# A change to a kernel

A Trainium2 kernel in raw Bass. Each change is traced through the code before it is run; then its result is given, and at the end why.

## The inputs

From the reference program:

~~~python
D_MODEL = 1024
BATCH = 1
SEQ = 256
DEPTH = 2
CTX_LEN = 256
GRID_W = 64
HEAD_DIM = 64
N_GROUPS = 4
GROUP_W = D_MODEL // N_GROUPS
MIX_W = N_GROUPS * GROUP_W
HEADS_PER_GROUP = GROUP_W // HEAD_DIM
CHUNK = 128
DIFF_D = HEAD_DIM // 2
NA_ROWS = 8
NA_COLS = 16
NA_QCOLS = 16
NA_KCOLS = 32
N_EXPERTS = 16
EXPERT_FF = D_MODEL
CAPACITY_FACTOR = 2
ROPE_BASE = 10000.0
EPS = 1e-6
DIFF_Q_BLOCK = 128
A_END = 2 * GROUP_W
B_END = A_END + GROUP_W
C_END = B_END + 3 * GROUP_W
IN_W = C_END + 3 * GROUP_W
N_MIXERS = 2
N_LRU_LAYERS = (DEPTH + 1) // 2
N_POOL_LAYERS = DEPTH // 2
D_FF = 11 * D_MODEL // 4
D_RNN = 5 * D_MODEL // 4
LRU_HEADS = 16
LRU_HEAD_DIM = D_RNN // LRU_HEADS
CONV_WIDTH = 4
LRU_C = 8.0
POOL_WINDOWS = (2, 4, 8, 16)
POOL_GROUPS = len(POOL_WINDOWS)
POOL_GROUP_DIM = D_MODEL // POOL_GROUPS
PLE_DIM = 256
RMS_EPS = 1e-6
_drawn_inputs = setup_inputs
def setup_inputs(seed=0):
    out = dict(first_inputs(seed))
    for name, value in second_inputs(seed + 1).items():
        if name != "x":
            out[name + "_2"] = value
    return out
def setup_inputs(seed=0):
    import zlib
    import numpy as np
    out = dict(_drawn_inputs(seed))
    spreads = {}
    factors = {'norm1_g': 5.895,
     'norm2_g': 5.801,
     'head_out_g': 4.436,
     'sgu_b': 199.858,
     'diff_qn_g': 8.0,
     'diff_kn_g': 8.0,
     'diff_lambda': 3.467,
     'na_qn_g': 8.0,
     'na_kn_g': 8.0,
     'na_rpb': 8.0,
     'lru_conv_b_2': 167.872,
     'lru_b_a_2': 200.0,
     'lru_b_x_2': 200.0,
     'pool_b_2': 56.217,
     'ple_norm_2': 194.432,
     'ffn1_norm_2': 8.0,
     'mix_norm_2': 5.462,
     'lru_w_a_2': 41.592,
     'lru_w_x_2': 23.392,
     'lru_a_param_2': 37.936,
     'pool_scale_2': 6.268,
     'ffn2_norm_2': 8.0,
     'lru_w_in_2': 8.0,
     'lru_conv_w_2': 8.0,
     'lru_w_out_2': 8.0,
     'ple_w_gate_2': 2.841}
    for name, (base, spread) in spreads.items():
        noise = np.random.default_rng([zlib.crc32(name.encode()), seed]).standard_normal(out[name].shape)
        drawn = base * np.exp(spread * noise) if base else spread * noise
        out[name] = jnp.asarray(drawn.astype(out[name].dtype))
    for name, factor in factors.items():
        out[name] = (out[name] * factor).astype(out[name].dtype)
    return out
~~~

## The kernel

This version passes the check below. Parts that the changes do not touch are left out, as marked.

~~~python
from contextlib import ExitStack
import math
import numpy as np
import concourse.bass as bass
from concourse import mybir
F32 = mybir.dt.float32
F32R = mybir.dt.float32r
BF16 = mybir.dt.bfloat16
ALU = mybir.AluOpType
ACT = mybir.ActivationFunctionType
AX = mybir.AxisListType.X
P = 128
D = 1024
KT = D // P
# ... lines 15 to 23 left out
EXPERTS = 16
# ... lines 25 to 30 left out
LRU_HEAD = D_RNN // 16
# ... lines 32 to 39 left out
SLOT = 4096
# ... lines 41 to 49 left out
ATT = {"cs_d": 2 * P, "cos_n": 2 * N, "sin_n": 2 * N, "no_bias": N}
# ... lines 51 to 62 left out
def lru_pairs():
    out = []
    for o in range(RT):
        first = o * P // LRU_HEAD * LRU_HEAD
        last = (o * P + P - 1) // LRU_HEAD * LRU_HEAD + LRU_HEAD - 1
        out += [(o, k) for k in range(first // P, last // P + 1)]
    return out
PAIRS = lru_pairs()
COUNTS = {
# ... lines 72 to 80 left out
    "h_turned": 8, "h_tok": 8,
# ... lines 82 to 102 left out
def build(nc, dram, out_t):
    ctx = ExitStack()
    with ctx:
# ... lines 106 to 108 left out
        def sem(name):
            if name not in sems:
                sems[name] = ctx.enter_context(nc.semaphore(name))
            return sems[name]
        def large(stack, suffix, dt):
            return [stack.enter_context(nc.sbuf_tensor(name + suffix, shape, dt)) for name, shape in (
                ("ring", [P, 4, SLOT]), ("ring_top", [P, SLOTS - 4, SLOT]), ("h_buf", [P, KT, 2 * N]), ("arena", [P, 16384]))]
        with ExitStack() as first:
            ring, ring_top, h_buf, arena = large(first, "", F32)
# ... lines 118 to 125 left out
        cond = sb("cond", [P, KT, 32])
# ... lines 127 to 137 left out
        ps = ctx.enter_context(nc.psum_tensor("ps", [P, 8, 512], F32))
        def part(lo, hi):
            return arena[:, lo:hi]
# ... lines 141 to 162 left out
        def ada_rows(step):
            return h_flat[:, 3584:4096] if step == 5 else part(15872, 16384)
# ... lines 165 to 186 left out
        def h_tok(l, t):
# ... lines 188 to 192 left out
            return at.rearrange("p (s g t) -> p s g t", g=4, t=N)
        def one_hot(e):
            at = 1536 + 4 * CAP * (e % 2)
            return part(at, at + 4 * CAP).rearrange("p (t s) -> p t s", t=4)
# ... lines 197 to 203 stand in the diff
            ("experts", 1, 10): [part(8192, 10240), part(4096, 6144)],
        }
        hid_exp, hid_exp_t = h_flat[:, 2048:2560], h_flat[:, 2560:3072]
        h_lead, h_rest = h_buf_r[:, :, 0:N], h_buf_r[:, :, N:2 * N]
# ... lines 208 to 266 left out
        PLAIN, HALVED = (1, 0), (1, SLOT)
        for l in range(LAYERS):
            if l == 0:
                stream(("ada", 0), *[PLAIN] * 4)
            stream(("w_in", l), HALVED, HALVED, HALVED, (2, SLOT), (1, KT * GROUP))
            if l == 0:
                for step in range(1, 5):
                    stream(("ada", step), *[PLAIN] * 4)
            stream(("w_out", l), HALVED, HALVED)
            if l == 0:
                stream(("ada", 5), *[PLAIN] * 4)
# ... lines 278 to 297 left out
        parts_of = [2 if n >= chunk_at["ffn", 0] and f else 1 for n, f in enumerate(halved)]
        for l in range(LAYERS):
            for c in range(2):
                parts_of[chunk_at["w_in", l] + c] = 2
        parts_of[chunk_at["w_out", 1] + 1] = 2
        for l in range(LAYERS):
            for c in range(3, 6):
                parts_of[expert_chunk(l, EXPERTS - 1) + c] = 2
        steps_of = list(parts_of)
# ... lines 307 to 334 left out
        def loaded(eng, n, j=0):
# ... lines 336 to 340 left out
            same = [m for m in range(n + 1) if slot_of[m] == slot_of[n] and j < parts_of[m]]
# ... lines 342 to 344 left out
        def halve_lead(act, n, j=None):
            for i in range(steps_of[n]) if j is None else (j,):
                loaded(act, n, i * parts_of[n] // steps_of[n])
                act.wait_ge(weights_used, rest_free[n])
                at = piece(n, i)
                act.activation(halves(n)[0][:, at], slot(n)[:, at], ACT.Copy).then_inc(sem("chunk_lead"), 1)
# ... lines 351 to 362 left out
        def _(sp):
# ... lines 364 to 376 left out
            def tables(n):
# ... lines 378 to 382 left out
                first = ATT["cs_d"]
                sp.dma_start(att[:, 0:first], dram["att"][:, 0:first]).then_inc(sem("cs_loaded"), 16)
                sp.dma_start(att[:, first:ATT_W], dram["att"][:, first:ATT_W]).then_inc(sem("att_loaded"), 16)
# ... lines 386 to 393 left out
            def load(n, name, width, lo=0, first=True, pieces=None):
                at = read_to.get(name, 0)
                if first and slot_free[n]:
                    sp.wait_ge(weights_used, slot_free[n])
                tables(n)
                width //= parts_of[n]
                pieces = range(parts_of[n]) if pieces is None else pieces
# ... lines 401 to 407 left out
            def load_home(name, l, c, array, at, pieces=None):
                src = dram[array][at:at + P * SLOT].rearrange("(p n) -> p n", p=P)
                homes = HOMES[name, l, c]
                width = SLOT // len(homes)
                for j in range(len(homes)) if pieces is None else pieces:
                    cols_ = src[:, width * j:width * j + width]
                    if len(homes[j].shape) == 3:
                        cols_ = cols_.rearrange("p (k t) -> p k t", k=KT)
                    sp.dma_start(homes[j], cols_).then_inc(sem("homes_loaded"), 16)
            def load_expert_home(l, c, pieces=None):
                e, which = divmod(c, 6)
                load_home("experts", l, c, ("exp_gate", "exp_up", "exp_down")[which // 2],
                          P * SLOT * (2 * (EXPERTS * l + e) + which % 2), pieces)
            def ada(step):
                first = read_to.get("ada_w", 0)
                for j in range(4):
                    if chunk_at["ada", step] + j in home_of:
                        read_to["ada_w"] += P * SLOT
                    else:
                        load(chunk_at["ada", step] + j, "ada_w", SLOT)
# ... lines 428 to 434 stand in the diff
                    load(n + c, "ffn_w", SLOT)
                for d in range(KT):
                    load(n + PAIRED + d, "ffn_w", FT * P)
            for l in range(LAYERS):
                n = chunk_at["w_in", l]
                if l == 0:
                    a = chunk_at["ada", 0]
                    load(n, "w_in", SLOT, pieces=(0,))
                    for i in range(2):
                        load(a + i, "ada_w", SLOT)
                    load(n, "w_in", SLOT, pieces=(1,))
                    for i in range(2, 4):
                        load(a + i, "ada_w", SLOT)
                    later_tables()
                else:
                    load(n, "w_in", SLOT)
                for i in range(1, 3):
                    load(n + i, "w_in", SLOT)
                head_tables(l)
                load(n + 3, "w_in", KT * GROUP)
                load(n + 3, "w_in", KT * GROUP, lo=KT * GROUP, first=False)
                load(n + 4, "w_in", KT * GROUP)
                if l == 0:
                    for step in range(1, 5):
                        ada(step)
                for i in range(2):
                    load(chunk_at["w_out", l] + i, "w_out", SLOT)
                if l == 0:
                    for step in range(5, 6):
                        ada(step)
                for e in range(EXPERTS):
                    for c in range(6):
# ... lines 467 to 476 left out
                        if expert_chunk(l, e) + c in home_of:
                            read_to[name] = read_to.get(name, 0) + P * SLOT
                        else:
                            load(expert_chunk(l, e) + c, name, SLOT)
                    if l and e == EARLY_PLE:
                        load(chunk_at["ple_proj", 0], "ple_w", 2 * D + 2 * N)
            for l in range(LAYERS):
                ffn(2 * l)
                if l == 0:
                    n = chunk_at["lru", 0]
                    for first, branch in ((n, D_RNN), (n + 5, 0)):
                        for i in range(0, RT, 4):
                            load(first + i // 4, "lru_w", D * min(4, RT - i))
# ... lines 490 to 500 left out
                load(n, "ple_w", SLOT)
                load(n + 1, "ple_w", SLOT)
# ... lines 503 to 555 left out
            pe.matmul(out, mean_w, squares(i)[:, KT - 1, :], start=False, stop=True).then_inc(sem("norm_mean"), 1)
# ... lines 557 to 567 left out
            act.wait_ge(sem("norm_mean"), i + 1)
            act.activation(rs[:, 0:width], ps[:, mean_bank(i), 0:width], ACT.Sqrt, bias=eps_col[:, 0:1]).then_inc(sem("norm_std"), 1)
# ... lines 570 to 573 left out
                .then_inc(sem("norm_std" if stream else "latent_mean_and_std"), 1)
        def square(act, i, d):
            act.activation(squares(i)[:, d, :], x_res[:, d, 0:N], ACT.Square).then_inc(sem("norm_squares"), 1)
        def lead(act, d, gain):
            act.activation(h_lead[:, d, :], x_res[:, d, 0:N], ACT.Copy, scale=gain(d)).then_inc(sem("norm_led"), 1)
# ... lines 579 to 605 left out
        def first_lead(act, s, half):
            for k in range(KT // 2 * half, KT // 2 * half + KT // 2):
                act.wait_ge(sem("norm_scaled"), first_order(s, k) + 1)
                act.activation(in_lead[:, k, N * s:N * s + N], in_exact[:, k, N * s:N * s + N], ACT.Copy)\
# ... lines 610 to 646 left out
                    dve.wait_ge(sem("norm_std"), i + 1)
# ... lines 648 to 656 left out
        def norm_dve(dve, link, i, rs, gain):
            width = norms[i][0]
            dve.wait_ge(sem("norm_std"), i + 1)
            link(dve.reciprocal(rs[:, 0:width], rs[:, 0:width]))
            norm_tiles(dve, i, rs, gain, range(KT))
        def tokens_of(l, j):
            s, which, a = j // 4, j // 2 % 2, j % 2
            return (which + s) % 2, 2 * s + a, (4, 5, 6, 1, 2, 3, 1, 2)[j]
        def turned_first(l):
            return 6 if l == 0 else 4
        def norm_tiles(dve, i, rs, gain, tiles):
            for k in tiles:
                for s in range(norms[i][1]):
                    lo = s * N
                    dve.scalar_tensor_tensor(h_buf[:, k, lo:lo + N], x_res[:, k, lo:lo + N], gain(k, s),
                                             rs[:, lo:lo + N], ALU.mult, ALU.mult).then_inc(sem("norm_scaled"), 1)
        def norm_tile(eng, i, k):
# ... lines 674 to 696 left out
        def _(pe):
# ... lines 698 to 708 left out
            def stay_busy(bank, times):
                one = zeros[:, :]
                four = bass.AP(one.tensor, one.offset, [list(one.ap[0]), [0, 4], list(one.ap[1])])
                for _ in range(times):
                    pe.matmul(ps[:, bank, :], one, four, start=True, stop=True, skip_group_check=True)
# ... lines 714 to 725 left out
            def ada_products(step, pieces=range(KT // 2)):
                n = chunk_at["ada", step]
                if 0 in pieces:
                    pe.wait_ge(sem("cond_ready"), 2)
                    pe.wait_ge(sem("ada_mod"), step + 1)
                for k in (2 * i + half for i in pieces for half in range(2)):
                    if k % 2 == 0:
                        chunk(n + k // 2)
                    for j in range(4):
                        at = 2048 * (k % 2) + 512 * j
                        c = n + k // 2
                        w = HOMES[home_of[c]][k % 2][:, 512 * j:512 * j + 512] if c in home_of else slot(c)[:, at:at + 512]
                        mm = pe.matmul(ps[32 * j:32 * j + 32, 7, :], cond[:, k, :], w, start=k == 0, stop=k == KT - 1)
                        if k == 0 and j == 0:
                            release(mm)
                    if k % 2:
                        mm.then_inc(weights_used, 1)
            def first_ada_products(half, c):
                n = chunk_at["ada", 0] + 2 * half + c
# ... lines 745 to 747 left out
                for k in range(KT // 2 * c, KT // 2 * c + KT // 2):
                    for j in range(4):
                        at = 1024 * (k % 4) + 256 * j
                        mm = pe.matmul(ps[32 * j:32 * j + 32, 7, 256 * half:256 * half + 256], cond[:, k, :],
                                       slot(n)[:, at:at + 256], start=k == 0, stop=k == KT - 1)
                mm.then_inc(weights_used, 1)
            def first_ada_turn(half):
                pe.wait_ge(sem("ada_rows"), half + 1)
                for b in range(2):
                    own = slice(256 * half + P * b, 256 * half + P * b + P)
                    mm = pe.transpose(ps[:, 6, own], ada_rows(0)[:, own], ident)
                mm.then_inc(sem("ada_turned"), 1)
            def ada_turn(step):
                pe.wait_ge(sem("ada_rows"), step + 2)
                for b in range(4):
                    mm = pe.transpose(ps[:, 7, P * b:P * b + P], ada_rows(step)[:, P * b:P * b + P], ident)
                mm.then_inc(sem("ada_turned"), 1)
            def projection(l):
# ... lines 766 to 806 left out
                while j < len(jobs):
# ... lines 808 to 813 left out
                    for k in range(KT):
                        if t == 0 and k * parts_of[base + c] % KT == 0:
                            halved_chunk(base + c, k * parts_of[base + c] // KT)
# ... lines 817 to 837 left out
            def fourier_tokens(l, s):
# ... lines 839 to 844 left out
                for nt in range(2):
                    step = 0
                    for a in range(2):
                        for w, table in enumerate((cos_n, sin_n)):
                            mm = pe.matmul(ps[:, fourier_bank(l, s), N * nt:N * nt + N], table[:, a, P * nt:P * nt + P],
                                           uv(l)[:, 2 * s + a, :, w, :], start=step == 0, stop=step == 3)
                            step += 1
# ... lines 852 to 861 left out
            def turn_qk(l, which, blocks):
                src = (qk_c, qk_d)[which]
                if which == 0:
                    for engine in ("act", "dve"):
                        pe.wait_ge(sem(f"proj_read_{engine}"), sum(j[4] == engine for j in proj_jobs(l)) + before(f"proj_read_{engine}", l))
                pe.wait_ge(sem("qk_ready"), which + 1 + before("qk_ready", l))
# ... lines 868 to 873 left out
            def attention_c(l):
# ... lines 875 to 895 left out
                for u, (q, h) in enumerate(todo):
# ... lines 897 to 908 left out
                    elif u + 3 == len(todo):
                        pe.wait_ge(sem("c_exp"), 2 * len(todo) + before("c_exp", l))
                        turn_qk(l, 1, (0, 2))
                    elif u + 2 == len(todo):
# ... lines 913 to 938 left out
            def attention_d(l):
                todo = units(l)
                d_scores(l, 1)
                if l == 0:
                    pe.wait_ge(sem("c_out"), 4)
                    ada_products(2)
# ... lines 945 to 952 left out
                for u, (q, h) in enumerate(todo):
                    if u + 2 < len(todo):
                        d_scores(l, u + 2)
                    if l == 0 and u == 0:
                        ada_turn(2)
                    if l == 0 and u in ADA_UNITS:
                        i = ADA_UNITS.index(u)
                        ada_products(3 + i // 4, (i % 4,))
                    if l == 0 and u in (6, 13):
                        ada_turn(3 if u == 6 else 4)
# ... lines 963 to 974 left out
            def merge(l):
                tiles = 4 if l == 0 else 2
                width = P * tiles
                if l:
                    stay_busy(5, 5)
# ... lines 980 to 993 left out
                for k in range(KT):
                    if k % 2 == 0:
                        if l and k == 2:
                            stay_busy(5, 2)
# ... lines 998 to 1010 left out
                for d in range(2, KT):
                    if d >= 6:
                        pe.wait_ge(sem("mix_added"), d - 5 + before("mix_added", l))
                    for k in range(KT):
                        if d == 4 and k * parts_of[n + 1] % KT == 0:
                            halved_chunk(n + 1, k * parts_of[n + 1] // KT)
# ... lines 1017 to 1058 left out
            def turn_tokens(l, j):
                half, t, bank = tokens_of(l, j)
                for k in range(4):
                    mm = pe.transpose(ps[:, bank, P * k:P * k + P], x_res[:, 4 * half + k, P * t:P * t + P], ident)
                mm.then_inc(sem("h_turned"), 1)
# ... lines 1064 to 1071 left out
                mm.then_inc(sem("norm_mean"), 1)
            def route(l):
                tiles = 4 if l == 0 else 2
                streams = tiles // 2
                rows_ = 48 if l == 0 else 16
                token_logits(l, 1)
# ... lines 1078 to 1098 stand in the diff
                for a in range(2):
                    mm = pe.transpose(ps[:, 0, 48 * a:48 * a + rows_], slot_id[0:rows_, P * a:P * a + P],
# ... lines 1101 to 1114 stand in the diff
                if e:
                    pe.wait_ge(sem("exp_silu"), e + before("exp_silu", l))
                for s in range(streams):
                    if s and e:
                        pe.wait_ge(sem("exp_hid"), e + before("exp_hid", l))
                    for a in range(2):
                        for q in range(4):
                            mm = pe.matmul(ps[CAP * q:CAP * q + CAP, s, 0:N], one_hot(e)[:, 2 * s + a, :],
                                           h_tok(l, 2 * s + a)[:, N * q:N * q + N], start=a == 0, stop=a == 1)
                    mm.then_inc(sem("picked"), 1)
            def pick_turns(l, e):
                streams = 2 if l == 0 else 1
                for s in range(streams):
                    pe.wait_ge(sem("picked_copied"), streams * e + s + 1 + before("picked_copied", l))
                    for b in range(2):
                        mm = pe.transpose(ps[:, TURN_BANKS[s], P * b:P * b + P], picked_tok[:, s, b, :], ident)
                    mm.then_inc(sem("picked_turned"), 1)
# ... lines 1132 to 1154 left out
            def expert_product(out, stationary, c, at, width, start, stop):
# ... lines 1156 to 1159 left out
                homes = HOMES[home_of[c]]
                j, at = divmod(at, SLOT // len(homes))
                if len(homes[j].shape) == 2:
                    return pe.matmul(out, stationary, homes[j][:, at:at + width], start=start, stop=stop)
# ... lines 1164 to 1169 stand in the diff
                width, blocks = column_groups(l)
                hid_t = hid_exp_t[:, 0:P * blocks].rearrange("p (b q m) -> p b q m", b=blocks, m=m)
                for e in range(EXPERTS):
                    g, j = divmod(e, 4)
# ... lines 1174 to 1176 left out
                    for which in range(2):
                        for k in range(KT):
                            c = n + 2 * which + k // 4
                            if k % 4 * parts_of[c] % 4 == 0:
                                loaded(pe, c, k % 4 // 2)
                            if k == 0 and which == 0 and e:
                                pe.wait_ge(sem("exp_silu"), e + before("exp_silu", l))
                            if k == 0 and which == 1 and e:
                                pe.wait_ge(sem("exp_hid"), e + before("exp_hid", l))
                            for q in range(D // width):
                                mm = expert_product(ps[q * m:q * m + m, which, 0:width], xe[:, k, :], c,
# ... lines 1188 to 1193 stand in the diff
                            spread_group(l, 0)
                    if j == 0 and g:
                        scatter_group(l, g - 1)
                    if e + 1 < EXPERTS:
# ... lines 1198 to 1205 left out
                    for k in range(KT):
                        c = n + 4 + k // 4
                        if k % 4 * parts_of[c] % 4 == 0:
                            loaded(pe, c, k % 4 // 2)
                        for q in range(D // width):
                            mm = expert_product(ps[q * m:q * m + m, 3, 0:width], hid_t[:, k % blocks, k // blocks, :], c,
# ... lines 1212 to 1217 stand in the diff
                        early_ple()
                scatter_group(l, 3)
            def early_ple():
                w = slot(chunk_at["ple_proj", 0])
# ... lines 1222 to 1232 left out
            def ffn(i, norm):
# ... lines 1234 to 1236 left out
                elif i == 1:
                    pe.wait_ge(sem("lru_added"), 4)
                elif i == 2:
                    pe.wait_ge(sem("ple_proj_copied"), 4)
                else:
                    pe.wait_ge(sem("norm_std"), POOL_NORM + 1)
# ... lines 1243 to 1257 left out
                                pe.wait_ge(sem("norm_std"), norm + 1)
# ... lines 1259 to 1310 left out
                mm.then_inc(sem("norm_mean"), 1)
            def lru(norm):
# ... lines 1313 to 1326 left out
                        pe.wait_ge(sem("norm_std"), norm + 1)
# ... lines 1328 to 1340 left out
                def gate_out(o, which):
                    return ps[:, 3 + o % 4, N * which:N * which + N]
                def own_tile(o):
# ... lines 1344 to 1347 left out
                    for which in range(2):
                        mm = pe.matmul(gate_out(o, which), slot(n + 3 + which)[:, at:at + P], l_x[:, o, :],
                                       start=which == 0, stop=False, skip_group_check=True)
                        release(mm)
                    return mm
                def shared_head(o, which):
                    upper, lower = (P * PAIRS.index(pair) for pair in ((o, o + 1), (o + 1, o)))
                    w = slot(n + 3 + which)
                    mm = pe.matmul(gate_out(o, which)[P // 2:P], w[:, upper + P // 2:upper + P], l_x[:, o + 1, :],
                                   start=False, stop=True, skip_group_check=True)
                    under = pe.matmul(gate_out(o + 1, which)[0:P // 2], w[:, lower:lower + P // 2], l_x[:, o, :],
# ... lines 1359 to 1361 left out
                for o in range(RT):
                    if o + 1 < RT:
                        mm = own_tile(o + 1)
                    if (o, o + 1) in PAIRS:
                        for which in range(2):
                            mm, under = shared_head(o, which)
# ... lines 1368 to 1386 left out
                stay_busy(1, 9)
# ... lines 1388 to 1400 left out
            def pooling():
                window = slot(chunk_at["pool", 0])[:, KT * GROUP:]
                stay_busy(3, 6)
# ... lines 1404 to 1455 left out
            stay_busy(5, 38)
            pe.wait_ge(sem("setup_loaded"), 16 * 4)
            for l in range(LAYERS):
                norm_pe(pe, release, 2 * l)
                if l == 0:
                    first_ada_products(0, 0)
                    stay_busy(5, 6)
                    first_ada_products(0, 1)
                    stay_busy(5, 2)
                    first_ada_turn(0)
                    stay_busy(5, 9)
                else:
                    stay_busy(6, 4)
# ... lines 1469 to 1473 left out
                if l == 0:
                    ada_products(1)
                fourier_channels(l)
                if l == 0:
                    ada_turn(1)
# ... lines 1479 to 1494 left out
            stay_busy(7, 3)
            for j, d in enumerate(PLE_ORDER):
                pe.wait_ge(sem("norm_squares"), KT * LAST_NORM + j + 1)
                mm = pe.matmul(ps[:, mean_bank(LAST_NORM), 0:N], mean_w, squares(LAST_NORM)[:, d, :], start=j == 0, stop=j == KT - 1)
                if j == 4:
                    stay_busy(7, 4)
            mm.then_inc(sem("norm_mean"), 1)
        @block.scalar
        def _(act):
            count = [0]
            def link(ins):
                count[0] += 1
                ins.then_inc(sem("act_chain"), 1)
                act.wait_ge(sem("act_chain"), count[0])
            def ada_group(step):
                act.wait_ge(weights_used, chunk_at["ada", step] + 4)
                act.activation(ada_rows(step), ps[:, 7, :], ACT.Copy).then_inc(sem("ada_rows"), 1)
            def first_ada(half):
                act.wait_ge(weights_used, chunk_at["ada", 0] + 2 * half + 2)
                own = slice(256 * half, 256 * half + 256)
                act.activation(ada_rows(0)[:, own], ps[:, 7, own], ACT.Copy).then_inc(sem("ada_rows"), 1)
            def projection(l, chunks, tiles=range(4)):
                for j, (c, t, lo, width, engine) in enumerate(proj_jobs(l)):
# ... lines 1518 to 1522 left out
                    elif c < 2:
                        ins = act.activation((qk_c, qk_d)[c][:, t, lo:lo + width], ps[:, j % 6, 0:width], ACT.Copy)
                    else:
                        tokens = 2 * N if l == 0 else N
                        ins = act.activation(fourier_in[:, t, 0:tokens], ps[:, j % 6, 0:tokens], ACT.Copy)
# ... lines 1528 to 1531 left out
            def qk_stats(l):
# ... lines 1533 to 1543 left out
                for w in range(2):
                    act.activation(dst[:, :, w, :], src[:, :, 1 - w, :], ACT.Copy).then_inc(sem("c_swapped"), 1)
# ... lines 1546 to 1553 left out
            def read_fourier_uv(l):
                for t in range(4 if l == 0 else 2):
# ... lines 1556 to 1558 left out
                    act.activation(uv_flat(l)[:, t, :], ps[:, uv_bank(l, t), :], ACT.Copy).then_inc(sem("uv_ready"), 1)
            def read_qk_t(l, which, blocks):
                for b in blocks:
                    act.wait_ge(sem("qk_turned"), (b + 1 if which == 0 else 5 + D_TURNS.index(b)) + before("qk_turned", l))
                    width = 512 if l == 0 or b >= 2 else N
                    act.activation(qk_t[:, b, 0:width], ps[:, b, 0:width], ACT.Copy).then_inc(sem("qk_t_act"), 1)
            def attention_c(l):
# ... lines 1566 to 1582 left out
                for u, (q, h) in enumerate(todo):
# ... lines 1584 to 1587 left out
                    act.activation(w_t[:, u % 2, 0:width // P, :].rearrange("p k f -> p (k f)"), ps[:, 6, 0:width],
                                   ACT.Copy).then_inc(sem("c_wt"), 1)
# ... lines 1590 to 1595 left out
            def attention_d(l):
# ... lines 1597 to 1610 left out
                for u in range(len(todo)):
                    if l == 0 and u in (5, 12):
                        ada_group(3 if u == 5 else 4)
# ... lines 1614 to 1625 left out
                    if l == 0 and u == 0:
                        ada_group(2)
# ... lines 1628 to 1631 left out
                    act.activation(w_t[:, u % 2, 0:width // P, :].rearrange("p k f -> p (k f)"), ps[:, 4 + u % 2, 0:width],
                                   ACT.Copy).then_inc(sem("d_wt"), 1)
            def y_squares(l, piece, own=None):
# ... lines 1635 to 1643 left out
                elif piece == 2:
                    act.wait_ge(sem("c_out"), tiles + before("c_out", l))
                elif piece == 3:
# ... lines 1647 to 1656 left out
            def lead_of_y(l, tiles_):
                for k in tiles_:
                    act.wait_ge(sem("y_turned"), k + 1 + before("y_turned", l))
                    width = 2 * N if l == 0 else N
                    act.activation(out_lead[:, k, 0:width], ps[:, Y_BANKS[k], 0:width], ACT.Copy,
                                   scale=head_gain(l)[:, k:k + 1]).then_inc(sem("y_t"), 1)
            def route(l):
                tiles = 4 if l == 0 else 2
                act.wait_ge(sem("norm_mean"), 2 * l + 2)
                act.activation(tok_rstd[:, 0:tiles], ps[:, 7, 64:64 + tiles], ACT.Sqrt, bias=eps_col[:, 0:1])\
                    .then_inc(sem("norm_std"), 1)
                act.activation(exp_table, eps_col[:, 0:1], ACT.Exp)
                act.wait_ge(sem("logits_shifted"), 1 + before("logits_shifted", l))
                act.activation(logit[:, 0:EXPERTS * tiles], logit[:, 0:EXPERTS * tiles], ACT.Exp).then_inc(sem("logits_exp"), 1)
                act.wait_ge(sem("tok_rstd"), 1 + before("tok_rstd", l))
                for j in range(2 * tiles):
                    half, t, bank = tokens_of(l, j)
# ... lines 1674 to 1682 stand in the diff
                    act.wait_ge(sem("picked"), streams * e + s + 1 + before("picked", l))
                    act.activation(picked_tok[:, s, :, :], ps[:, s, 0:N].rearrange("p (b f) -> p b f", b=2), ACT.Copy)\
                        .then_inc(sem("picked_copied"), 1)
            def experts(l):
# ... lines 1687 to 1689 left out
                for e in range(EXPERTS):
                    g, j = divmod(e, 4)
                    first = expert_chunk(l, e)
                    act.wait_ge(weights_used, first + 2)
# ... lines 1694 to 1696 left out
                    if e == 0:
                        for s in range(streams):
                            act.wait_ge(sem("spread"), s + 1 + before("spread", l))
                            act.activation(aff_bc, ps[:, 4:8, 0:N], ACT.Copy).then_inc(sem("aff_copied"), 1)
                    if e + 1 < EXPERTS:
                        pick_copies(l, e + 1)
                    act.wait_ge(sem("exp_turned"), e + 1 + before("exp_turned", l))
                    act.activation(hid_exp_t[:, 0:P * blocks], ps[:, 2, 0:P * blocks], ACT.Copy).then_inc(sem("exp_hid_t"), 1)
                    act.wait_ge(weights_used, first + 6)
                    act.wait_ge(sem("scatter_ready"), streams + before("scatter_ready", l))
                    for out, own in expert_pieces(l, j, 0):
                        ins = act.activation(out, own, ACT.Copy)
                    ins.then_inc(sem("o_read"), 1)
            def ffn_evict(i, c):
# ... lines 1711 to 1714 left out
                act.activation(gates, ps[:, bank:bank + 2, N:2 * N], ACT.Copy).then_inc(sem("ffn_products_rest"), 1)
# ... lines 1716 to 1718 left out
                act.activation(hidden, ps[:, up:up + 2, N:2 * N], ACT.Copy).then_inc(sem("ffn_products_rest"), 1)
# ... lines 1720 to 1722 left out
                act.activation(hid[:, 2 * c:2 * c + 2, 0:N], hidden, ACT.Copy).then_inc(sem("ffn_led"), 1)
# ... lines 1724 to 1727 left out
            def down_rest(i, d):
                if not narrow(i, d):
                    act.wait_ge(sem("ffn_summed"), KT * i + d + 1)
                    act.activation(down_f[:, d % 2, :], ps[:, d, N:2 * N], ACT.Copy).then_inc(sem("ffn_down_rest"), 1)
# ... lines 1732 to 1755 left out
            def lru():
# ... lines 1757 to 1786 left out
                for o in range(RT):
                    act.wait_ge(sem("lru_out"), o + 1)
                    act.activation(y_lead[:, o, :], l_gate[:, o, :], ACT.Copy).then_inc(sem("lru_led"), 1)
# ... lines 1790 to 1797 left out
            def pool_gains():
                n, gain = chunk_at["pool", 0], norm_gain("mix_norm", 1)
                loaded(act, n)
                for k in range(KT):
                    w = slot(n)[:, GROUP * k:GROUP * k + GROUP]
                    act.activation(w, w, ACT.Copy, scale=gain(k)).then_inc(sem("pool_gained"), 1)
# ... lines 1804 to 1808 left out
            def pooling():
                gain = norm_gain("ffn2_norm", 1)
                act.wait_ge(sem("norm_mean"), POOL_NORM + 1)
                act.activation(tok_rstd[:, 0:2], ps[:, 0, 0:2], ACT.Sqrt, bias=eps_col[:, 0:1]).then_inc(sem("norm_std"), 1)
                act.wait_ge(sem("tok_rstd"), 1 + before("tok_rstd", LAYERS))
                for g in (0, 2):
                    act.wait_ge(sem("pool_mapped"), g + 1)
                    for t in range(2):
                        ins = act.activation(pool_z[:, t, N * g:N * g + N], ps[:, 4 + g, N * t:N * t + N], ACT.Copy,
# ... lines 1818 to 1825 left out
            def ple_copies(l):
                for p in range(4):
                    act.wait_ge(sem("ple_proj"), 4 * l + p + 1)
                    act.activation(proj_of(l)[:, 2 * p:2 * p + 2, :], ps[:, 4 + p, :].rearrange("p (d t) -> p d t", d=2), ACT.Copy)\
# ... lines 1830 to 1873 left out
            act.activation(cond[:, :, 0:2], cond_in[:, :, :], ACT.Silu).then_inc(sem("cond_ready"), 1)
            act.wait_ge(sem("setup_made"), SETUP["memsets"])
            for l in range(LAYERS):
# ... lines 1877 to 1917 left out
                if l == 0:
                    ada_group(1)
# ... lines 1920 to 1961 left out
        def _(dve):
# ... lines 1963 to 1972 left out
            def ada_group(step):
                l, i = divmod(step, 3)
                dve.wait_ge(sem("ada_turned"), step + 2)
                turned = ps[:, 7, :].rearrange("p (b j s) -> p j b s", b=4, j=4)[:, :, :, 0:2]
                bias = vec1[:, l, 16 * i:16 * i + 16].rearrange("p (j b) -> p j b", b=4)
                dst = mod[:, l, 16 * i:16 * i + 16, :].rearrange("p (j b) s -> p j b s", b=4)
                for s in range(2):
                    ins = dve.tensor_tensor(dst[:, :, :, s], turned[:, :, :, s], bias, ALU.add)
                    if s == 0:
                        link(ins)
                ins.then_inc(sem("ada_mod"), 1)
                dve.wait_ge(sem("ada_mod"), step + 2)
            def first_ada(half):
# ... lines 1986 to 1988 left out
                for j in range(2):
                    first = KT * j + 4 * half
                    bias = vec1[:, 0, first:first + 4].rearrange("p (i b) -> p i b", b=2)
                    dst = mod[:, 0, first:first + 4, :].rearrange("p (i b) s -> p i b s", b=2)
# ... lines 1993 to 2001 left out
            def gains(l, which):
                dst, at, name = ((gain1, KT, "norm1_g"), (gain2, 4 * KT, "norm2_g"))[which]
# ... lines 2004 to 2092 left out
            def read_qk_t(l, which, blocks):
                for b in blocks:
                    dve.wait_ge(sem("qk_turned"), (b + 1 if which == 0 else 5 + D_TURNS.index(b)) + before("qk_turned", l))
# ... lines 2096 to 2156 left out
            def attention_d(l):
# ... lines 2158 to 2164 left out
                for u in range(len(todo)):
                    if l == 0 and u in (1, 7, 14):
                        ada_group({1: 2, 7: 3, 14: 4}[u])
# ... lines 2168 to 2207 left out
            def merge(l):
# ... lines 2209 to 2212 left out
                for d in range(KT):
                    if d == 2 and parts_of[n] == 2:
# ... lines 2215 to 2229 left out
            def route(l):
# ... lines 2231 to 2239 left out
                dve.wait_ge(sem("norm_std"), 2 * l + 2)
# ... lines 2241 to 2265 left out
                dve.wait_ge(sem("route_turned"), 2 + before("route_turned", l))
                turned = ps[:, 0, 0:96].rearrange("p (a r) -> p a r", a=2)
                dve.wait_ge(sem("h_turned"), 2 * tiles + before("h_turned", l))
                for s in range(streams):
# ... lines 2270 to 2280 stand in the diff
                    link(dve.tensor_copy(rows_of[0:64, :, :].rearrange("p w (a t) -> p w a t", a=2), none))
                    link(dve.tensor_copy(rows_of[0:EXPERTS, 0, :], aff))
                    link(dve.tensor_copy(rows_of[0:EXPERTS, 1, :], slot_id[32 * s:32 * s + EXPERTS, :]))
                    dve.tensor_tensor(rows_of[32:32 + EXPERTS, 0, :], aff, rows_of[0:EXPERTS, 0, :], ALU.subtract)\
# ... lines 2285 to 2313 left out
            def experts(l):
                streams = 2 if l == 0 else 1
                width, _ = column_groups(l)
                for e in range(EXPERTS):
                    g, j = divmod(e, 4)
                    first = expert_chunk(l, e)
# ... lines 2320 to 2322 left out
                    dve.wait_ge(weights_used, first + 4)
# ... lines 2324 to 2337 left out
                    dve.wait_ge(weights_used, first + 6)
# ... lines 2339 to 2377 left out
                dve.wait_ge(sem("norm_std"), i + 1)
# ... lines 2379 to 2497 left out
                dve.wait_ge(sem("norm_std"), POOL_NORM + 1)
# ... lines 2499 to 2570 left out
            dve.memset(cond[:, :, :], 0.0).then_inc(sem("cond_ready"), 1)
            dve.memset(zeros[:, :], 0.0).then_inc(sem("setup_made"), 1)
            dve.wait_ge(sem("setup_loaded"), 16 * 4)
            for l in range(LAYERS):
# ... lines 2575 to 2578 left out
                    dve.wait_ge(sem("norm_std"), 1)
# ... lines 2580 to 2609 left out
                if l == 0:
                    ada_group(1)
# ... lines 2612 to 2708 left out
def host_layout(a):
# ... lines 2710 to 2713 left out
    both = [np.concatenate([feat(a[n + "_2"][l]) for l in range(LAYERS)], 1)
            for n in ("ffn1_norm", "mix_norm", "ffn2_norm", "ple_norm")]
# ... lines 2716 to 2741 left out
    def ffn_pieces(i):
        l, which = divmod(i, 2)
        gate, up, down = (a[f"ffn{which + 1}_w_{w}_2"][l] for w in ("gate", "up", "down"))
# ... lines 2745 to 2758 left out
        both = [krows(w, 0, 2).reshape(P, -1) for w in (a["ple_w_proj_2"][l], a["p_2"][l, 0].T)]
        return [np.concatenate(both, 1)] + [np.concatenate([cols(gate, P * d, P * d + P) for d in range(half, KT, 2)], 2)
                                            for half in range(2)]
    def ada_pieces():
        for l in range(LAYERS):
            for i in range(3):
                w = a["ada_w"][l][:, 2048 * i:2048 * i + 2048]
# ... lines 2766 to 2785 left out
    cond = np.stack([a["c"][0], a["c_ctx"]]).reshape(2, KT, P).transpose(2, 1, 0)
    router = a["router_w"].reshape(LAYERS, KT, P, EXPERTS).transpose(2, 0, 1, 3).reshape(P, -1)
    return {
        "tokens": krows(np.concatenate([a["x"][0], a["ctx"][0]]).T, 0, KT), "cond_t": cond, "vec1": vec1, "vec2": vec2,
        "rows": np.broadcast_to(rows[:, None, :], (LAYERS, P, ROWS_W)), "router": router,
        "sgu_t": a["sgu_w"].transpose(0, 3, 1, 2), "rel_bias": rel_bias,
        "ada_w": in_order(ada_pieces()),
# ... lines 2793 to 2813 left out
~~~

## The check

Each version is built for the chip and then run in the instruction-level simulator with its race detector on. The run must end, and the outputs must be finite and agree with the reference within bounds. A version can fail by a data race, a semaphore race, a deadlock, NaN or inf, wrong values, a read of memory that it has not written, or a refusal by the build. The simulator fills memory that was never written with NaN and refuses most reads of bytes that still belong to an earlier tile. The race detector takes semaphore waits and drains, with what follows from them, as order. Queue order serves between TensorE's matmuls and transposes, except in the row-tile case below; on another engine it does not order a compute instruction's write after an earlier compute instruction's read, whatever the distance. It also counts as data races, when nothing orders them, two engines on one PSUM bank and 32-partition quadrant, reads included; two matmuls from different row tiles of one tiling mode into one bank and quadrant; and two Pool instructions in which different Q7 cores both read or both write the same 16 partitions, the cores being counted from each operand's start partition. A wait on an engine's compute instruction covers its earlier compute instructions. Most reads of SBUF or PSUM bytes last written under another tensor's name are refused, padding included.

## Change 1, to the kernel above

~~~diff
--- before.py
+++ after.py
@@ -197,7 +197,7 @@
         picked_tok = part(1024, 1536).rearrange("p (s b f) -> p s b f", s=2, b=2)
         HOMES = {
             ("experts", 0, 2): [part(10240, 14336)],
-            ("ada", 5, 0): [part(8192, 10240), part(14336, 16384)],
+            ("ada", 5, 3): [part(8192, 10240), part(14336, 16384)],
             ("experts", 1, 3): [part(14336, 16384), part(6144, 8192)],
             ("experts", 1, 8): [part(2048, 4096), x_res[:, :, N:2 * N]],
             ("experts", 1, 9): [part(10240, 14336)],
@@ -428,7 +428,7 @@
                 if step == 5:
                     sp.wait_ge(sem("d_pv"), len(units(0)))
                     load_expert_home(0, 2)
-                    load_home("ada", 5, 0, "ada_w", first)
+                    load_home("ada", 5, 3, "ada_w", first + 3 * P * SLOT)
             def ffn(i):
                 n = chunk_at["ffn", i]
                 for c in range(PAIRED):
@@ -1078,21 +1078,22 @@
                 token_means(l)
                 sum_logits(l)
                 pe.wait_ge(sem("mix_added"), KT + before("mix_added", l))
-                first = 3 if l == 0 else turned_first(l)
-                for j in range(first):
-                    turn_tokens(l, j)
+                if l == 0:
+                    ada_products(5, (0,))
+                else:
+                    for j in range(turned_first(l)):
+                        turn_tokens(l, j)
                 pe.wait_ge(sem("aff"), 1 + before("aff", l))
                 for t in range(tiles):
                     mm = pe.transpose(ps[0:EXPERTS, 0, P * t:P * t + P], logit[:, EXPERTS * t:EXPERTS * t + EXPERTS], ident)
                 mm.then_inc(sem("route_turned"), 1)
-                for j in range(first, turned_first(l)):
-                    turn_tokens(l, j)
                 if l == 0:
-                    ada_products(5, (0,))
+                    for j in range(turned_first(l)):
+                        turn_tokens(l, j)
+                    ada_products(5, (1,))
                     for j in range(turned_first(l), 8):
                         pe.wait_ge(sem("h_tok"), j - 2)
                         turn_tokens(l, j)
-                    ada_products(5, (1, 2))
                 else:
                     stay_busy(3, 26)
                 pe.wait_ge(sem("slots"), 1 + before("slots", l))
@@ -1101,14 +1102,14 @@
                                       ident[0:rows_, 0:rows_])
                 mm.then_inc(sem("route_turned"), 1)
                 if l == 0:
-                    ada_products(5, (3,))
+                    ada_products(5, (2,))
                 else:
                     stay_busy(3, 2)
                 pe.wait_ge(sem("h_tok"), 2 * tiles + before("h_tok", l))
                 pick_products(l, 0)
+                pick_turns(l, 0)
                 if l == 0:
-                    ada_turn(5)
-                pick_turns(l, 0)
+                    ada_products(5, (3,))
             def pick_products(l, e):
                 streams = 2 if l == 0 else 1
                 pe.wait_ge(sem("one_hot"), e + 1 + before("one_hot", l))
@@ -1164,6 +1165,12 @@
                 tiles = width // N
                 return pe.matmul(out.rearrange("p (a n) -> p a n", a=tiles), stationary,
                                  homes[j][:, at // N:at // N + tiles, :], start=start, stop=stop)
+            def wait_busy(l, e, c, k):
+                if l and e >= EXPERTS - 2:
+                    if parts_of[c] == 2 and k % 2:
+                        stay_busy(6, 4)
+                    elif parts_of[c] == 1 and k % 4 == 3:
+                        stay_busy(6, 9)
             def experts(l):
                 m = 2 * CAP if l == 0 else CAP
                 streams = m // CAP
@@ -1188,6 +1195,10 @@
                                                     D * (k % 4) + width * q, width, k == 0, k == KT - 1)
                             if k % 4 == 3:
                                 mm.then_inc(weights_used, 1)
+                            if l == e == which == 0 and k == 3:
+                                ada_turn(5)
+                            if (which, k) != (1, KT - 1):
+                                wait_busy(l, e, c, k)
                         if e == 0 and l == 0:
                             spread_group(l, which)
                         elif e == 0 and which:
@@ -1212,6 +1223,7 @@
                                                 D * (k % 4) + width * q, width, k == 0, k == KT - 1)
                         if k % 4 == 3:
                             mm.then_inc(weights_used, 1)
+                        wait_busy(l, e, c, k)
                         if k == 3 and e + 1 < EXPERTS:
                             pick_turns(l, e + 1)
                     if l and e == EARLY_PLE:
@@ -1674,9 +1686,9 @@
                     act.wait_ge(sem("h_turned"), j + 1 + before("h_turned", l))
                     act.activation(h_tok(l, t)[:, 512 * half:512 * half + 512], ps[:, bank, :], ACT.Copy, scale=tok_rstd[:, t:t + 1])\
                         .then_inc(sem("h_tok"), 1)
+                pick_copies(l, 0)
                 if l == 0:
                     ada_group(5)
-                pick_copies(l, 0)
             def pick_copies(l, e):
                 streams = 2 if l == 0 else 1
                 for s in range(streams):
@@ -2270,11 +2282,11 @@
                     ins = dve.tensor_copy(slot_tokens[:, 2 * s:2 * s + 2, :], turned[:, :, 32 * s:32 * s + EXPERTS])
                 link(ins)
                 pick_one_hot(l, 0)
-                if l == 0:
-                    ada_group(5)
                 pick_scaled(l, 0)
                 pick_one_hot(l, 1)
                 for s in range(streams):
+                    if s:
+                        ada_group(5)
                     aff, rows_of = aff_t[32 * s:32 * s + EXPERTS, :], spread_rows[:, s, :, :]
                     none = zeros[0:64, :]
                     none = bass.AP(none.tensor, none.offset, [list(none.ap[0]), [0, 2], [0, 2], list(none.ap[1])])
~~~

### Trace

1. The diff, in order.
- HOMES: the resident ada step 5 chunk changes from 0 to 3, at the same arena columns 8192:10240 and 14336:16384.
- SP: `load_home("ada", 5, 3, ...)` at source offset `first + 3 * P * SLOT`.
- PE `route`, l=0: `ada_products(5, (0,))` goes ahead of the `aff` wait. All six first turns follow the logit transposes. Pieces 1, 2 and 3 are spread over later points, and `ada_turn(5)` leaves `route`.
- PE `wait_busy`: dummy matmuls into bank 6, only for l=1 and e >= 14.
- PE `experts`: `ada_turn(5)` after k == 3 of which == 0, e == 0, l == 0, into bank 7. There are two `wait_busy` calls.
- ACT `route`: `pick_copies(l, 0)` comes ahead of `ada_group(5)`.
- DVE `route`: `ada_group(5)` moves into the spread loop at s = 1.

2. Home source and count. Does the moved home read the right bytes? `first` is taken before the j loop. Chunks 0, 1, 2 use `load` and take offsets 0, 1, 2 times `P * SLOT`, and j = 3 steps `read_to` once. The home reads offset 3. Both parts are 2048 wide, and `HOMES[home_of[c]][k % 2]` picks row block k = 6 or 7. That agrees with `width = SLOT // 2`. Values match.

3. Order of `weights_used`. PE consumes pieces 0, 1, 2, 3 once each, then expert chunk 0. At k = 1, 3, 5, 7 it increments, four in total, so ACT's `chunk_at["ada", 5] + 4` is reached after piece 3. The order is kept.

4. Deadlock. DVE does `pick_one_hot(0)`, `pick_scaled(0)`, `pick_one_hot(1)`, the s = 0 rows, and then waits for `ada_turned >= 7`. PE needs one_hot 1, ACT's picked copies and the scaled operand, all earlier than that wait, then runs piece 3 and k = 0..3 of expert 0. ACT does the copies first, then waits for four pieces. PE reaches `ada_turn(5)`, waiting for `ada_rows >= 7`, which ACT supplies. No cycle appears in the printed lines.

5. Bank 7 at the early `ada_products(5, (0,))`. Which reads of bank 7 are outstanding? Its matmuls write `ps[32 * j:32 * j + 32, 7, :]` for j = 0..3, all four quadrants and all 512 columns, with `start=k == 0`. ACT in `route` waits `norm_mean` 2 and executes `act.activation(tok_rstd[:, 0:tiles], ps[:, 7, 64:64 + tiles], ACT.Sqrt, ...)`. At l = 0 that is columns 64:68 of bank 7, written by the token means. The read and the ada write share the bank and every quadrant.

6. Waits between them. After `token_means(l)` and `sum_logits(l)`, the printed PE wait is `mix_added >= 8`. This concerns residual additions made in the merge and says nothing about ACT's Sqrt. Then `ada_products` waits `cond_ready >= 2` and `ada_mod >= 6`. `ada_group(4)` already brought `ada_mod` to step + 2 = 6 during attention. `chunk(n)` concerns the weights' arrival, though its body is left out. `release(mm)` is called on the already issued matmul, so it cannot hold it back.

7. Previously the `aff` wait stood before the first write. `aff` follows DVE's wait on `norm_std` 2 and the exponentials, so it put ACT's Sqrt ahead of the ada products. Now `aff >= 1` comes after the products. ACT's read starts only after the `norm_mean` increment, and PE can issue the ada matmuls right after that same point. Column 64 is also the end of 4 tiles times 16 experts, which suggests the logits sit in columns 0:64 of the same bank, but their lines are left out.

8. Could `sum_logits` close this? Its body is left out. The function printed just ahead of `route` ends in `mm.then_inc(sem("norm_mean"), 1)`. If that is `sum_logits`, nothing but `mix_added` follows the signal. If it is `token_means`, only an unseen wait on `norm_std` or later inside `sum_logits` would order the two. The printed lines show none. The Trainium skill's PSUM page says a TensorE write together with a ScalarE read in one bank and quadrant raises a collision, even at disjoint columns; here the columns overlap too.

9. Bank 7 at the late end. `ada_turn(5)` writes bank 7, and DVE's `ada_group(5)` reads it through `turned = ps[:, 7, :]`. PE goes on with which == 0 and then `spread_group(l, 0)`; ACT later copies `ps[:, 4:8, 0:N]`, so the spread writes bank 7. Formerly every spread row followed `ada_group(5)` on DVE, so a wait on them covered that read. Now the s = 0 rows precede it. If `spread_group(l, 0)` waits only for those rows, its write is not ordered after DVE's read. Its waits are left out, so this is a second possible race of the same class.

10. Other places. Home 3 is read later, and the `h_tok` addresses are left out. ACT writes `h_flat[:, 3584:4096]` later than before, clear of `hid_exp` and `hid_exp_t`, which end at 3072; the `xe` address is left out. `wait_busy` writes bank 6 at l = 1 for experts 14 and 15. Expert outputs use banks 0, 1 and 3, and `hid_t` comes through bank 2. The spread into 4:8 ended at e = 0. `scatter_group`'s banks and TURN_BANKS are left out, so bank 6 there cannot be settled.

11. Weighing. Homes, counts and wait order hold on the printed lines. The early `ada_products(5, (0,))` writes all of bank 7 with no printed wait covering ACT's Sqrt read of columns 64:68, a lack that holds on every schedule. The spread over bank 7 is a weaker second case. The forecast is a data race on PSUM bank 7 in layer 0's route, with the unseen `sum_logits` the main doubt.

Verdict before the run: it fails with a data race (chance of passing: 14 in 100).

### Result

The version failed with a data race.

~~~text
PsumBankConflict: PSUM bank conflict (core 0): Activation READ(ps) and the earlier PE WRITE(ps) both use PSUM bank 7, partitions 0-31, and nothing orders them: the earlier instruction is PE instruction #1274 and engine Activation is only synchronized with PE instructions through #1265.
Prior Instruction I-2531 :  PE Matmult out=[dt.float32@ps_set+3584:[[4096, 32], [1, 512]]] in=[dt.float32@ring_top_set+10240:[[12288, 128], [1, 512]], dt.float32@cond_set+32:[[256, 128], [1, 32]]] start_tensor_calc=False stop_tensor_calc=False tile_size=(128, 32) tile_position=(0, 0) 
Current Instruction I-13788 : ACT Activation wait:S[norm_mean]>=2 out=[dt.float32@small_set+468:[[512, 128], [1, 4]]] in=[dt.float32@ps_set+3648:[[4096, 128], [1, 4]], dt.float32@eps_col_set:[[1, 128], [1, 1]], 1, 0] func=ActivationFunctionType.Sqrt  update:S[norm_std]++1
~~~

## Trying a fix

Steps 5 to 7 found it: PE instruction #1274 is `ada_products(5, (0,))`, I-13788 ACT's Sqrt after `norm_mean` 2. PE needs `norm_std` 2, and `logits_shifted` for DVE's likely logit reads there. Step 9's spread over bank 7 needs `ada_mod` 7, so a wait for it is put ahead of the call too.

~~~diff
--- before.py
+++ after.py
@@ -1080,4 +1080,6 @@
                 pe.wait_ge(sem("mix_added"), KT + before("mix_added", l))
                 if l == 0:
+                    pe.wait_ge(sem("norm_std"), 2)
+                    pe.wait_ge(sem("logits_shifted"), 1)
                     ada_products(5, (0,))
                 else:
@@ -1201,4 +1203,5 @@
                                 wait_busy(l, e, c, k)
                         if e == 0 and l == 0:
+                            pe.wait_ge(sem("ada_mod"), 7)
                             spread_group(l, which)
                         elif e == 0 and which:
~~~

The Sqrt and the logit shift now precede the first ada write, which still runs ahead of `aff`. The spread follows DVE's read of the step 5 turns. Neither wait can close a cycle on printed lines: DVE reaches both increments without the spread. The remaining risks are unseen: `wait_busy` in bank 6 during the last two experts, arena columns of the later home read, and ring order. Passing is more likely than not. Chance of passing: 66 in 100.

The patched version passed the check.

The pass confirms that ordering the Sqrt before `ada_products(5, (0,))` cures the fault; the patched version was not run on a chip. The other two waits rest on left-out lines, and none of the three was tested alone, so "Step 9's spread over bank 7 needs `ada_mod` 7" is unproven. "Neither" and "both increments" miscount: there are three waits, and ACT increments `norm_std`. Piece 0's overlap with the Sqrt and logit shift is given up.

## Why change 1 failed

The check states the deciding rule: two engines on one PSUM bank and 32-partition quadrant, reads included, need an order. Before the change PE's `aff` wait stood ahead of the ada products and supplied it. By the Trainium skill's PSUM page, an overlap on a chip raises `PSUM_COLLISION` and can return wrong data; moreover, `start=k == 0` can overwrite the means before they are read.

The trace in hindsight. Steps 5 to 7 decided it, and they hold. Step 8 left `sum_logits` open; the message settles that no wait in it orders the pair. Step 7's claim that `aff` formerly followed the Sqrt rested partly on left-out DVE lines. Step 9's second suspicion rested on unseen waits too, and the runs do not settle it: the first stopped at the Sqrt, and the patched version already had the `ada_mod` wait. Step 4's freedom from deadlock is borne out for the patched version, and no fault showed in bank 6, which step 10 left unsettled, in the simulator only.

To carry over. When a matmul group is moved ahead of a semaphore wait, list every other engine's pending read or write in the bank and quadrants it writes, and check whether that wait was what ordered the two, and whether another wait still does.
